# A change to a kernel

A Trainium2 kernel in raw Bass. Each change is traced through the code before it is run; then its result is given, and at the end why.

## The inputs

From the reference program:

~~~python
D_MODEL = 1024
BATCH = 1
SEQ = 2048
DEPTH = 1
HEAD_DIM = 64
ATTN_WIDTH = D_MODEL // 2
N_HEADS = ATTN_WIDTH // HEAD_DIM
N_KV_HEADS = 2
KV_GROUP = N_HEADS // N_KV_HEADS
KV_WIDTH = N_KV_HEADS * HEAD_DIM
WINDOW = 128
ATTN_BLOCK = 128
ROPE_THETA = 10000.0
NEG_INF = -1e30
LRU_WIDTH = D_MODEL - ATTN_WIDTH
LRU_BLOCKS = 8
LRU_BLOCK_DIM = LRU_WIDTH // LRU_BLOCKS
CONV_WIDTH = 4
LRU_C = 8.0
MIX_WIDTH = ATTN_WIDTH + LRU_WIDTH
IN_WIDTH = ATTN_WIDTH + 2 * KV_WIDTH + 2 * LRU_WIDTH
N_EXPERTS = 64
TOP_K = 8
N_GROUPS = 8
TOPK_GROUPS = 4
D_EXPERT = D_MODEL // 4
ROUTED_SCALE = 2.5
MOE_BLOCK = 128
ALPHA = (2.0 * DEPTH) ** 0.25
BETA = (8.0 * DEPTH) ** -0.25
NORM_EPS = 1e-5
kernel_name = "hymba_swa_rglru_moe_deepnorm"
_drawn_inputs = setup_inputs
def setup_inputs(seed: int = 0) -> dict:
    key = jax.random.key(seed)
    ks = jax.random.split(key, 32)
    L = DEPTH
    f32 = jnp.float32
    def nrm(k, shape, scale):
        return jax.random.normal(k, shape, f32) * scale
    u = jax.random.uniform(ks[8], (L, LRU_WIDTH), f32, minval=0.9, maxval=0.999)
    s = u ** (1.0 / LRU_C)
    lam = jnp.log(s) - jnp.log1p(-s)
    return {
        "x": nrm(ks[0], (BATCH, SEQ, D_MODEL), 1.0),
        "w_in": nrm(ks[1], (L, D_MODEL, IN_WIDTH), D_MODEL ** -0.5),
        "conv_w": nrm(ks[2], (L, CONV_WIDTH, LRU_WIDTH), CONV_WIDTH ** -0.5),
        "conv_b": nrm(ks[3], (L, LRU_WIDTH), 0.02),
        "w_rg": nrm(ks[4], (L, LRU_BLOCKS, LRU_BLOCK_DIM, LRU_BLOCK_DIM), LRU_BLOCK_DIM ** -0.5),
        "b_rg": nrm(ks[5], (L, LRU_WIDTH), 0.02),
        "w_ig": nrm(ks[6], (L, LRU_BLOCKS, LRU_BLOCK_DIM, LRU_BLOCK_DIM), LRU_BLOCK_DIM ** -0.5),
        "b_ig": nrm(ks[7], (L, LRU_WIDTH), 0.02),
        "lam": lam,
        "sinks": nrm(ks[9], (L, N_HEADS), 0.5),
        "g_attn": 1.0 + nrm(ks[10], (L, ATTN_WIDTH), 0.02),
        "g_lru": 1.0 + nrm(ks[11], (L, LRU_WIDTH), 0.02),
        "w_out": nrm(ks[12], (L, MIX_WIDTH, D_MODEL), MIX_WIDTH ** -0.5 * BETA),
        "ln1_g": 1.0 + nrm(ks[13], (L, D_MODEL), 0.02),
        "ln1_b": nrm(ks[14], (L, D_MODEL), 0.02),
        "w_router": nrm(ks[15], (L, D_MODEL, N_EXPERTS), D_MODEL ** -0.5),
        "e_bias": nrm(ks[16], (L, N_EXPERTS), 0.01),
        "w_gate": nrm(ks[17], (L, N_EXPERTS, D_MODEL, D_EXPERT), D_MODEL ** -0.5),
        "w_up": nrm(ks[18], (L, N_EXPERTS, D_MODEL, D_EXPERT), D_MODEL ** -0.5),
        "w_down": nrm(ks[19], (L, N_EXPERTS, D_EXPERT, D_MODEL), D_EXPERT ** -0.5 * BETA),
        "ws_gate": nrm(ks[20], (L, D_MODEL, D_EXPERT), D_MODEL ** -0.5),
        "ws_up": nrm(ks[21], (L, D_MODEL, D_EXPERT), D_MODEL ** -0.5),
        "ws_down": nrm(ks[22], (L, D_EXPERT, D_MODEL), D_EXPERT ** -0.5 * BETA),
        "ln2_g": 1.0 + nrm(ks[23], (L, D_MODEL), 0.02),
        "ln2_b": nrm(ks[24], (L, D_MODEL), 0.02),
    }
def setup_inputs(seed=0):
    import zlib
    import numpy as np
    out = dict(_drawn_inputs(seed))
    spreads = {}
    factors = {'b_rg': 4.924, 'b_ig': 4.215, 'sinks': 4.88, 'ln2_g': 2.912, 'ln2_b': 2.849}
    for name, (base, spread) in spreads.items():
        noise = np.random.default_rng([zlib.crc32(name.encode()), seed]).standard_normal(out[name].shape)
        drawn = base * np.exp(spread * noise) if base else spread * noise
        out[name] = __import__('jax').numpy.asarray(drawn.astype(out[name].dtype))
    for name, factor in factors.items():
        out[name] = (out[name] * factor).astype(out[name].dtype)
    return out
~~~

## The kernel

This version passes the check below. Parts that the changes do not touch are left out, as marked.

~~~python
from contextlib import ExitStack
import numpy as np
import concourse.bass as bass
from concourse import mybir
P = 128
D = 1024
SEQ = 2048
TILES = SEQ // P
KC = D // P
HD = 64
HEADS = 8
KVH = 2
# ... lines 13 to 20 left out
GROUPS = TILES // GROUP
EXPERTS = 64
TOP_K = 8
# ... lines 24 to 26 left out
FE = 256
ROUTED_SCALE = 2.5
BLOCKS = SEQ * TOP_K // P + EXPERTS
ROW_W = D + EXPERTS
ROWS = SEQ + P
# ... lines 32 to 36 left out
AHEAD = 4
TURN = 4
WORDS = BLOCKS + AHEAD
NEXT_BIT, RANK_BIT, FIRST_BIT = 6, 12, 19
F = mybir.dt.float32
# ... lines 42 to 48 left out
    def __init__(self, sem, per_turn, lead=0):
        self.sem, self.per_turn, self.lead = sem, per_turn, lead
# ... lines 51 to 55 left out
    def __init__(self, ctx, nc, name, shape, uses, sem, lead=0):
# ... lines 57 to 65 left out
def numbered(names, banks):
    return {n: (banks[i % len(banks)], i // len(banks)) for i, n in enumerate(names)}
def bcast(ap, axis, n):
    pairs = [list(x) for x in ap.ap]
    pairs.insert(axis, [0, n])
    return bass.AP(tensor=ap.tensor, offset=ap.offset, ap=pairs)
def mixer(nc, passed, x, w_in, conv_w, conv_b, w_rg, b_rg, w_ig, b_ig, lam, sinks, g_attn, g_lru,
          ident_h, cos_h, sin_h, mask_h, maskf_h, mixed, ssa, ssl):
    spent = []
    with ExitStack() as ctx:
        def sb(name, shape, dt=F):
            return ctx.enter_context(nc.sbuf_tensor(name, shape, dt))
        def sem(name, per_turn=1):
            spent.append(nc.alloc_semaphore(name=name))
            return Marks(spent[-1], per_turn)
        win = sb("win", [P, KC, IN_W])
        xs = [sb(f"xs{i}", [P, D]) for i in range(GROUP)]
# ... lines 83 to 100 left out
        sp = sb("sp", [P, 8, LC])
        nsink = sb("nsink", [P, HEADS])
        first = sb("first", [P, GROUPS])
        tiny = sb("tiny", [P, 1])
        ones = sb("ones", [P, 1])
# ... lines 106 to 112 left out
        S = sb("S", [P, HEADS, P])
# ... lines 114 to 141 left out
        consts_in = sem("consts_in", 0)
# ... lines 143 to 146 left out
        zeroed = sem("zeroed", 0)
# ... lines 148 to 178 left out
        def _(sp_):
# ... lines 180 to 184 left out
            with nc.allow_non_contiguous_dma("small constants"):
                sp_.dma_start(cos[:], cos_h.rearrange("(n p) d -> p n d", p=P)).then_inc(consts_in.sem, 16)
                sp_.dma_start(sin[:], sin_h.rearrange("(n p) d -> p n d", p=P)).then_inc(consts_in.sem, 16)
                sp_.dma_start(low[:], mask_h).then_inc(consts_in.sem, 16)
                sp_.dma_start(keep[:], maskf_h).then_inc(consts_in.sem, 16)
                sp_.dma_start(cw[:], conv_w[0].rearrange("k (c p) -> p k c", p=P)).then_inc(consts_in.sem, 16)
                for dst, v in ((cb, conv_b), (brg, b_rg), (big, b_ig), (gat, g_attn), (glr, g_lru)):
                    sp_.dma_start(dst, v[0].rearrange("(c p) -> p c", p=P)).then_inc(consts_in.sem, 16)
                sp_.dma_start(nsink[:], bcast(sinks[0], 0, P)).then_inc(consts_in.sem, 16)
                sp_.wait_ge(zeroed.sem, 2)
                for w_, t_ in ((w_rg, wr), (w_ig, wi)):
                    wv = w_[0].rearrange("(c h) i j -> h i c j", h=2)
                    for h in range(2):
                        sp_.dma_start(t_[h * HD:(h + 1) * HD, :, h * HD:(h + 1) * HD], wv[h]).then_inc(consts_in.sem, 16)
            sp_.wait_ge(consts_in.sem, 16 * N_CONST + 32)
# ... lines 200 to 204 left out
            def load_x(t, g):
# ... lines 206 to 208 left out
                with sp_.If(g < GROUPS - 1):
                    row = nc.s_assert_within(((g + 2) & (GROUPS - 1)) * GT + t * P, 0, SEQ - P,
# ... lines 211 to 237 left out
        def _(pool):
            nc.gpsimd.memset(wr[:], 0.0).then_inc(zeroed.sem, 1)
            nc.gpsimd.memset(wi[:], 0.0).then_inc(zeroed.sem, 1)
            pool.wait_ge(zeroed.sem, 2)
# ... lines 242 to 245 left out
            nc.gpsimd.memset(tiny[:], 1e-30).then_inc(zeroed.sem, 1)
            nc.gpsimd.memset(ones[:], 1.0).then_inc(zeroed.sem, 1)
            nc.gpsimd.memset(first[:, 1:], 0.0).then_inc(zeroed.sem, 1)
            nc.gpsimd.memset(first[:, 0:1], NEG).then_inc(zeroed.sem, 1)
# ... lines 250 to 264 left out
        def _(act):
# ... lines 266 to 274 left out
            act.wait_ge(zeroed.sem, 6)
# ... lines 276 to 290 left out
            def prev_scores(t, g, halves=range(2)):
                for r in halves:
                    psS.full.wait(act, g, 2 * t + r + 1)
                    carry_wait(act, passed)
                    bias = first[:, bass.ds(g, 1)] if t == 0 else 0.0
# ... lines 296 to 319 left out
            with act.Fori(0, GROUPS) as g:
# ... lines 321 to 325 left out
                act.wait_ge(consts_in.sem, 16 * N_CONST + 32)
# ... lines 327 to 367 left out
        def _(dve):
            dve.wait_ge(consts_in.sem, 16 * N_CONST + 32)
# ... lines 370 to 378 left out
            def rope_part(part, t, g):
                name, lo, nh = (("q", 0, HEADS), ("kv", HEADS, KVH))[part]
# ... lines 381 to 387 left out
                r0 = R0[:, lo:lo + nh, :].rearrange("p h (s d) -> p h s d", s=2)
                r1 = R1[:, lo:lo + nh, :].rearrange("p h (s d) -> p h s d", s=2)
# ... lines 390 to 413 left out
            def current(t, g, r):
                prev_s.wait(dve, g, 2 * t + r + 1)
                carry_wait(dve, passed)
                nc.vector.copy_predicated(heads_of[r], bcast(bcast(low[:], 1, 2), 1, KVH),
                                          psS.tile[:, :, :, P:2 * P]).then_inc(psS.done.sem, 1)
            def scores_max(t, g):
# ... lines 420 to 426 left out
                nc.vector.tensor_tensor(ds, nm, nsink[:], ALU.subtract).then_inc(ds_s.sem, 1)
# ... lines 428 to 432 left out
            def evac_p(t, g):
                b, u = T[f"p{t}"]
                b.wait_full(dve, g, u)
                nc.vector.tensor_tensor(PTc[:], b.tile[:], bcast(keep[:, 0, :], 1, HEADS), ALU.mult)
                nc.vector.tensor_tensor(PTp[:], b.tile[:], bcast(keep[:, 1, :], 1, HEADS), ALU.mult).then_inc(b.done.sem, 1)
            def evac_o(t, g):
# ... lines 439 to 442 left out
                nc.vector.tensor_tensor(O[:].rearrange("p (h d) -> p h d", h=HEADS),
                                        b.tile[:].rearrange("p (h d) -> p h d", h=HEADS),
                                        bcast(rden, 2, HD), ALU.mult).then_inc(b.done.sem, 1)
            def evac_ot(t, g):
# ... lines 447 to 452 left out
                nc.vector.tensor_tensor(MT[t % 2][:], b.tile[:, 0:4, :], bcast(gat, 2, P), ALU.mult).then_inc(b.done.sem, 1)
            with dve.Fori(0, GROUPS) as g:
# ... lines 455 to 517 left out
                nc.vector.tensor_tensor(XC[:], XC[:], bcast(glr, 2, GT), ALU.mult).then_inc(lrT_s.sem, 1)
# ... lines 519 to 523 left out
        def _(pe):
# ... lines 525 to 607 left out
            with pe.Fori(0, GROUPS) as g:
# ... lines 609 to 616 left out
                pe.wait_ge(consts_in.sem, 16 * N_CONST + 32)
# ... lines 618 to 632 left out
                for t in range(1, GROUP):
                    for n, ks in enumerate((early, late)):
# ... lines 635 to 659 left out
                for t in range(GROUP):
                    for c in (0, LC - 1):
                        m = nc.tensor.matmul(b.tile[:, t:t + 1], A2[:, c, t * P:(t + 1) * P], ones[:, 0:1],
# ... lines 663 to 671 left out
    def wait(self, eng, sem, behind=0, per=1, of=None):
# ... lines 673 to 708 left out
def output_and_route(nc, passed, x, w_out, ln1_g, ln1_b, w_router, e_bias, ident_h, before_h, mixed, ssa, ssl,
                     htab, hT_d, mask, cum, raw_gu, prefetch, row_out, hT_out, spent):
    with ExitStack() as ctx:
        def sb(name, shape, dt=F):
            return ctx.enter_context(nc.sbuf_tensor(name, shape, dt))
        def ps(name, shape):
            return ctx.enter_context(nc.psum_tensor(name, shape, F))
        def sem(name):
            return ctx.enter_context(nc.semaphore(name))
        wo = raw_gu[:].rearrange("p s k n -> p (s k n)").rearrange("p (k n) -> p k n", n=D)
        wo_hi = sb("wo_hi", [P, KC, D], FR)
        wo_lo = sb("wo_lo", [P, KC, D], FR)
        wr = sb("wrouter", [P, KC, EXPERTS])
        ident = sb("ident2", [P, P])
        before = sb("before", [P, EGROUPS, EGROUPS])
        gain = sb("gain1", [P, D])
        bias = sb("bias1", [P, D])
# ... lines 726 to 730 left out
        xt = [sb(f"xt{i}", [P, D]) for i in range(2)]
        mT_hi = [sb(f"mT_hi{i}", [P, KC, P], FR) for i in range(2)]
        mT_lo = [sb(f"mT_lo{i}", [P, KC, P], FR) for i in range(2)]
        xa = sb("xa", [P, D])
        z = sb("z", [P, D])
        zn = sb("zn", [P, D])
        row = [sb(f"row{i}", [P, ROW_W]) for i in range(2)]
# ... lines 738 to 762 left out
        consts_in = sem("consts2_in")
# ... lines 764 to 791 left out
        def _(sp):
# ... lines 793 to 802 left out
            def stores(s):
                s.wait(sp, w_s)
                carry_wait(sp, passed)
                sp.dma_start(htab[bass.ds(s.n * P, P), :], row[s.slot][:]).then_inc(row_out[s.slot], 16)
                s.wait(sp, hT_s)
                carry_wait(sp, passed)
                sp.dma_start(hT_d[bass.ds(s.n, 1)].rearrange("a p k t -> p (a k) t"),
                             hT[s.slot][:]).then_inc(hT_out[s.slot], 16)
# ... lines 811 to 821 left out
        def _(pool):
            nc.gpsimd.memset(eps[:], EPS).then_inc(consts_set, 1)
            nc.gpsimd.memset(nhalf[:], -0.5).then_inc(consts_set, 1)
            nc.gpsimd.memset(cum[:, 0, :], 0.0).then_inc(consts_set, 1)
# ... lines 826 to 833 left out
            def low(s):
                s.wait(pool, mhi_s)
                carry_wait(pool, passed)
                nc.gpsimd.tensor_tensor(mT_lo[s.slot][:], mT[s.slot][:], mT_hi[s.slot][:], ALU.subtract).then_inc(mlo_s, 1)
            two_deep(pool, TILES, low, rsqrt)
        @block.scalar
        def _(act):
            with nc.allow_non_contiguous_dma("small constants"):
                act.dma_start(wr[:], w_router[0].rearrange("(k p) n -> p k n", p=P)).then_inc(consts_in, 16)
                act.dma_start(ident[:], ident_h).then_inc(consts_in, 16)
                act.dma_start(before[:], bcast(before_h, 0, P)).then_inc(consts_in, 16)
                act.dma_start(gain[:], bcast(ln1_g[0], 0, P)).then_inc(consts_in, 16)
                act.dma_start(bias[:], bcast(ln1_b[0], 0, P)).then_inc(consts_in, 16)
                act.dma_start(ebias[:], bcast(e_bias[0], 0, P)).then_inc(consts_in, 16)
# ... lines 848 to 850 left out
            def high(s):
                s.wait_slot(act, mixed_in, per=16)
                if not isinstance(s.n, int) or s.n >= 2:
                    act.wait_ge(proj_s, (s.n - 1) * 2)
                nc.scalar.activation(mT_hi[s.slot][:], mT[s.slot][:], ACT.Copy).then_inc(mhi_s, 1)
            for c in range(KC):
                act.wait_ge(wo_in[c // 2], 16)
                nc.scalar.activation(wo_hi[:, c, :], wo[:, c, :], ACT.Copy).then_inc(wohi_s, 1)
                if c == 0:
                    high(Step(0, 0))
            def head(s):
                if not (isinstance(s.n, int) and s.n == TILES - 1):
                    high(s.next())
# ... lines 864 to 869 left out
            def turned(s):
                s.wait(act, hTps_s)
                act.wait_ge(hT_out[s.slot], 16 * s.turn)
# ... lines 873 to 879 left out
        def _(dve):
# ... lines 881 to 883 left out
            for c in range(KC):
                dve.wait_ge(wohi_s, c + 1)
                nc.vector.tensor_tensor(wo_lo[:, c, :], wo[:, c, :], wo_hi[:, c, :], ALU.subtract).then_inc(wolo_s, 1)
            dve.wait_ge(consts_in, 16 * 6)
# ... lines 888 to 910 left out
            def gain_bias(s):
                s.wait(dve, zn_s)
                dve.wait_ge(row_out[s.slot], 16 * s.turn)
                nc.vector.tensor_tensor(row[s.slot][:, 0:D], zn[:], gain[:], ALU.mult).then_inc(zg_s, 1)
                s.wait(dve, zg_s)
                nc.vector.tensor_tensor(row[s.slot][:, 0:D], row[s.slot][:, 0:D], bias[:], ALU.add).then_inc(h_s, 1)
            def chain(s, done):
                def link(ins):
                    nonlocal done
                    done += 1
                    ins.then_inc(topk_s, 1)
                    dve.wait_ge(topk_s, s.n * TOPK_STEPS + done)
                    return done
# ... lines 924 to 932 left out
            def group_order(s):
                link = chain(s, 2)
                link(nc.vector.tensor_tensor(gs[:], g8[:, :, 0], g8[:, :, 1], ALU.add))
                gj = bcast(gs[:], 1, EGROUPS)
                gi = bcast(gs[:], 2, EGROUPS)
# ... lines 938 to 941 left out
            def choose(s):
# ... lines 943 to 946 left out
                link(nc.vector.tensor_tensor(msel[:].rearrange("p (g e) -> p g e", g=EGROUPS),
                                             sel[:].rearrange("p (g e) -> p g e", g=EGROUPS),
                                             bcast(gm[:], 2, EG_SIZE), ALU.mult))
                link(nc.vector.tensor_tensor(msel[:].rearrange("p (g e) -> p g e", g=EGROUPS),
                                             msel[:].rearrange("p (g e) -> p g e", g=EGROUPS),
                                             bcast(gneg[:], 2, EG_SIZE), ALU.add))
# ... lines 953 to 958 left out
                nc.vector.tensor_tensor(cum[:, bass.ds(s.n + 1, 1), :].rearrange("p a e -> p (a e)"),
                                        cum[:, bass.ds(s.n, 1), :].rearrange("p a e -> p (a e)"), m, ALU.add).then_inc(wt_s, 1)
# ... lines 961 to 966 left out
                nc.vector.tensor_scalar(row[s.slot][:, D:ROW_W], wts[:], wrec[:], ROUTED_SCALE,
# ... lines 968 to 970 left out
        def _(pe):
# ... lines 972 to 980 left out
            def half(s, acc, k0, h):
                for n, (left, right) in enumerate(((mT_hi, wo_hi), (mT_hi, wo_lo), (mT_lo, wo_hi))):
                    if n == 2 and k0 == 0 and h == 0:
                        s.wait(pe, mlo_s)
                    for k in range(4):
                        m = nc.tensor.matmul(acc[:, h, :], left[s.slot][:, k0 + k, :], right[:, k0 + k, h * 512:(h + 1) * 512],
# ... lines 987 to 990 left out
            def turn(s):
                pe.wait_ge(consts_in, 16 * 6)
# ... lines 993 to 1004 left out
def place_and_share(nc, ident_h, tri_h, token_h, blockno_h, iota_h, pad_h, mask, cum, dpf, dbf, tv, table, n_turns, idx,
                    shared_in, raw_gu, raw_d, htab, hT_d, acc, prefetch_first, prefetch_second, row_out, hT_out):
    with ExitStack() as ctx:
        def sb(name, shape, dt=F):
            return ctx.enter_context(nc.sbuf_tensor(name, shape, dt))
        def ps(name, shape):
            return ctx.enter_context(nc.psum_tensor(name, shape, F))
        def sem(name):
            return ctx.enter_context(nc.semaphore(name))
        BF = mybir.dt.bfloat16
        s_gu = sb("s_gu", [P, 2, KC, 2 * FE], FR)
        s_d = sb("s_d", [P, 2, FE // P, D], FR)
        tri = sb("tri", [P, P], BF)
        ones = sb("ones3", [P, P], BF)
        maskb = sb("maskb", [P, TILES, EXPERTS], BF)
        cumb = sb("cumb", [P, TILES + 1, EXPERTS], BF)
        trif = sb("trif", [P, P])
        ident = sb("ident3", [P, P])
        token = sb("token", [P, TILES])
        blockno = sb("blockno", [P, 2])
        iota = sb("iota", [P, BLOCKS])
        pad = sb("pad", [P, 1])
# ... lines 1027 to 1029 left out
        one = sb("one", [P, EXPERTS])
# ... lines 1031 to 1046 left out
        hT_lo = [sb(f"hT_lo{i}", [P, KC, P], FR) for i in range(2)]
        h = [sb(f"h4_{i}", [P, D]) for i in range(2)]
        sg = sb("sg", [P, FE])
        H = [sb(f"H4_{i}", [P, FE]) for i in range(2)]
        HT_hi = sb("HT4_hi", [P, FE // P, P], FR)
        HT_lo = sb("HT4_lo", [P, FE // P, P], FR)
        out = [sb(f"out4_{i}", [P, D]) for i in range(2)]
        OP = [sb(f"OP{i}", [P, TOP_K, P], FR) for i in range(2)]
# ... lines 1055 to 1061 stand in the diff
        psG = [ps(f"psG{i}", [P, 2 * FE]) for i in range(2)]
        psH = ps("psH", [P, 512])
        psY = ps("psY", [P, 2, 512])
        consts_in = sem("consts3_in")
        late_in = sem("late3_in")
        seq = sem("place_seq")
# ... lines 1068 to 1073 stand in the diff
        row_s = sem("row_s")
        shared_hi_s = sem("shared_hi_s")
        shared_lo_s = sem("shared_lo_s")
        pads_out = sem("pads_out")
        hThi_s = sem("hThi4_s")
        hTlo_s = sem("hTlo4_s")
        hT_in = [sem(f"hT4_in{i}") for i in range(2)]
# ... lines 1081 to 1092 left out
        idx_s = sem("idx_s")
        gu_pieces = [(raw_gu[:, 1, 2 * c:2 * c + 2, :], s_gu[:, 0, 2 * c:2 * c + 2, :], s_gu[:, 1, 2 * c:2 * c + 2, :]) for c in range(KC // 2)]
        d_pieces = [(raw_d[:, 1, c, :], s_d[:, 0, c, :], s_d[:, 1, c, :]) for c in range(FE // P)]
        PIECES = len(gu_pieces) + len(d_pieces)
        block = ctx.enter_context(nc.Block())
        @block.sync
        def _(sp):
            def load_hT(n):
                sp.wait_ge(hT_out[n % 2], 16 * (n // 2 + 1))
                if n >= 2:
                    sp.wait_ge(hTlo_s, n - 1)
                sp.dma_start(hT[n % 2][:], hT_d[n]).then_inc(hT_in[n % 2], 16)
            def load_h(n):
                sp.wait_ge(row_out[n % 2], 16 * (n // 2 + 1))
                if n >= 2:
                    sp.wait_ge(out_s, n - 1)
                sp.dma_start(h[n % 2][:], htab[n * P:(n + 1) * P, 0:D]).then_inc(h_in[n % 2], 16)
            def store(n):
                sp.wait_ge(out_s, n + 1)
# ... lines 1112 to 1126 stand in the diff
            sp.wait_ge(shared_hi_s, PIECES)
            sp.wait_ge(shared_lo_s, PIECES)
            prefetch_second(sp)
            for n in range(TILES):
                store(n)
                if n + 2 < TILES:
                    load_h(n + 2)
                if n + 4 < TILES:
# ... lines 1135 to 1152 stand in the diff
                if n >= 2:
                    act.wait_ge(gu_s, n - 1)
                nc.scalar.activation(hT_hi[n % 2][:], hT[n % 2][:], ACT.Copy).then_inc(hThi_s, 1)
            def silu(n):
                act.wait_ge(gu_s, n + 1)
                if n:
                    act.wait_ge(H_s, n)
                nc.scalar.activation(sg[:], psG[n % 2][:, 0:FE], ACT.Silu).then_inc(silu_s, 1)
            def high_HT(n):
                act.wait_ge(HTps_s, n + 1)
# ... lines 1163 to 1172 stand in the diff
            silu(0)
            for n in range(TILES):
                if n + 2 < TILES:
                    high(n + 2)
                if n + 1 < TILES:
                    silu(n + 1)
                high_HT(n)
        @block.vector
        def _(dve):
            done = [0]
            def link(ins):
                done[0] += 1
                ins.then_inc(seq, 1)
                dve.wait_ge(seq, done[0])
            def low(n):
                dve.wait_ge(hThi_s, n + 1)
                nc.vector.tensor_tensor(hT_lo[n % 2][:], hT[n % 2][:], hT_hi[n % 2][:], ALU.subtract).then_inc(hTlo_s, 1)
# ... lines 1190 to 1194 left out
            def low_HT(n):
                dve.wait_ge(HThi_s, n + 1)
                nc.vector.tensor_tensor(HT_lo[:], psH[:, 0:FE].rearrange("p (a b) -> p a b", a=2), HT_hi[:],
                                        ALU.subtract).then_inc(HTlo_s, 1)
            def one_hot(n):
                if n >= 2:
                    dve.wait_ge(disp_s, n - 1)
                for k in range(TOP_K):
                    nc.vector.tensor_scalar(OP[n % 2][:, k, :], iota[:, 0:P], dpf[:, n, k:k + 1], None, ALU.is_equal)
                    last = nc.vector.tensor_scalar(OB[n % 2][:, k, :], iota[:], dbf[:, n, k:k + 1], tv[:, n, k:k + 1],
                                                   ALU.is_equal, ALU.mult)
                last.then_inc(hot_s, 1)
            def finish(n):
                dve.wait_ge(y_s, n + 1)
# ... lines 1209 to 1214 stand in the diff
            def expert_starts():
                dve.wait_ge(count_s, 1)
                link(nc.vector.tensor_scalar(nbi[:], psC[:, 0:EXPERTS], float(P - 1), None, ALU.add))
                link(nc.vector.tensor_scalar(nbj[:], nbi[:], 7, None, ALU.arith_shift_right))
                link(nc.vector.tensor_copy(nb[:], nbj[:]))
                link(nc.vector.tensor_tensor_scan(out=bend[:], data0=one[:], data1=nb[:], initial=0.0, op0=ALU.mult, op1=ALU.add))
                link(nc.vector.tensor_tensor(bs[:], bend[:], nb[:], ALU.subtract))
                link(nc.vector.tensor_scalar(bst[:], bs[:], float(P), 1.0, ALU.mult, ALU.add))
            def positions():
                dve.wait_ge(count_s, 3)
                nc.vector.tensor_tensor(dm, psRank[:], bcast(bst[:], 1, TILES), ALU.add).then_inc(dm_s, 1)
                dve.wait_ge(dm_s, 1)
                link(nc.vector.tensor_tensor(dm, dm, mask[:], ALU.mult))
                for n in range(TILES):
                    last = nc.vector.max(d8[:, n, :], dm[:, n, :])
                link(last)
                link(nc.vector.tensor_scalar(di[:], d8[:], -1.0, None, ALU.add))
                link(nc.vector.tensor_scalar(dj[:], di[:], P - 1, None, ALU.bitwise_and))
# ... lines 1233 to 1245 stand in the diff
                link(nc.vector.tensor_reduce(be[:, 0, j:j + 1], cmp[:], AX.X, ALU.add))
                link(nc.vector.tensor_scalar(cmp[:], bs[:], bclamp[:, j:j + 1], None, ALU.is_le))
                link(nc.vector.tensor_tensor(cmp[:], cmp[:], used[:], ALU.mult))
                link(nc.vector.tensor_reduce(be[:, 1, j:j + 1], cmp[:], AX.X, ALU.add))
                link(nc.vector.tensor_scalar(cmp[:], rank[:], be[:, 1, j:j + 1], None, ALU.is_le))
                link(nc.vector.tensor_reduce(be[:, 2, j:j + 1], cmp[:], AX.X, ALU.add))
                link(nc.vector.tensor_scalar(cmp[:], bs[:], blockno[:, j:j + 1], None, ALU.is_equal))
# ... lines 1253 to 1261 left out
                                                        op0=ALU.mult, op1=ALU.add))
                nc.vector.scalar_tensor_tensor(out=code[:], in0=be[:, 3, :], scalar=float(1 << FIRST_BIT), in1=at,
                                               op0=ALU.mult, op1=ALU.add).then_inc(be_s, 1)
            def write_table():
                dve.wait_ge(row_s, 2)
                nc.vector.tensor_copy(table[:, 0:WORDS], psC[0:1, 0:WORDS])
                nc.vector.memset(table[:, WORDS:WORDS + W_SLOTS], 0)
# ... lines 1269 to 1285 stand in the diff
                    low(n + 2)
                if n + 1 < TILES:
                    product(n + 1)
                low_HT(n)
                one_hot(n)
                finish(n)
                if n == 4:
                    ranks_of_used()
                elif n in (5, 6):
                    block_words(n - 5)
                elif n == 7:
                    codes()
                elif n == 9:
# ... lines 1299 to 1321 stand in the diff
                            pe.wait_ge((shared_hi_s, None, shared_lo_s)[part], k // 2 + 1)
                        m = nc.tensor.matmul(psG[n % 2][:], left[n % 2][:, k, :], s_gu[:, right, k, :],
# ... lines 1324 to 1330 stand in the diff
                for c in range(2):
                    m = nc.tensor.transpose(psH[:, c * P:(c + 1) * P], H[n % 2][:, c * P:(c + 1) * P], ident[:])
                m.then_inc(HTps_s, 1)
# ... lines 1334 to 1340 stand in the diff
                    m = nc.tensor.matmul(psD[:, 0:BLOCKS], OP[n % 2][:, k, :], OB[n % 2][:, k, :], start=False, stop=False,
                                         skip_group_check=True)
                m.then_inc(disp_s, 1)
            def down(n):
                if n:
                    pe.wait_ge(out_s, n)
                else:
                    pe.wait_ge(shared_hi_s, PIECES)
                    pe.wait_ge(shared_lo_s, PIECES)
                pe.wait_ge(HThi_s, n + 1)
                for hf in range(2):
                    for part, (left, right) in enumerate(((HT_hi, 0), (HT_hi, 1), (HT_lo, 0))):
                        if part == 2 and hf == 0:
                            pe.wait_ge(HTlo_s, n + 1)
                        for c in range(2):
                            m = nc.tensor.matmul(psY[:, hf, :], left[:, c, :], s_d[:, right, c, hf * 512:(hf + 1) * 512],
# ... lines 1357 to 1371 left out
            nc.tensor.matmul(psD[:, 0:BLOCKS], zr[:, 0:P], zr[:], start=False, stop=True, skip_group_check=True).then_inc(disp_s, 1)
# ... lines 1373 to 1375 left out
def experts(nc, passed, w_gate, w_up, w_down, ident_h, htab, acc, table, n_turns, idx, wgu, wd, loaded):
    with ExitStack() as ctx:
        def sb(name, shape, dt=F):
            return ctx.enter_context(nc.sbuf_tensor(name, shape, dt))
        def ps(name, shape):
            return ctx.enter_context(nc.psum_tensor(name, shape, F))
        def sem(name):
            return ctx.enter_context(nc.semaphore(name))
# ... lines 1384 to 1386 left out
        d_hi = sb("d_hi", [P, 2, FE // P, D], FR)
        d_lo = sb("d_lo", [P, 2, FE // P, D], FR)
        ident = sb("ident5", [P, P])
        xg = [sb(f"xg{i}", [P, ROW_W]) for i in range(2)]
# ... lines 1391 to 1397 left out
        y = [sb(f"y5_{i}", [P, D]) for i in range(2)]
# ... lines 1399 to 1427 left out
        def load(eng, ap, high):
            _, v = nc.values_load_multi_w_load_instructions(
                ap, engines=[eng.engine], min_val=0, max_val=high,
                skip_runtime_bounds_check_because="the tables hold block counts and expert numbers clamped on the chip")
            return v
        def within(v, low, high):
            return nc.s_assert_within(v, low, high, skip_runtime_bounds_check_because="the table's fields have these ranges")
        class Entry:
# ... lines 1436 to 1445 left out
            def first(self):
                return self.word >> FIRST_BIT
        def entries(eng, first, n):
            ap = table[0:1, first:first + n] if isinstance(first, int) else table[0:1, bass.ds(first, n)]
            return [Entry(v) for v in load(eng, ap, (1 << FIRST_BIT + 1) - 1)]
        GU_SPLITS = 2
        def parts(raw, slot):
            def piece(t, at, k):
                return t[:, bass.ds(at, 1) if not isinstance(at, int) else slice(at, at + 1), k, :].rearrange("p a k n -> p (a k) n")
            for t, hi, lo, k in ((wgu, gu_hi, gu_lo, slice(0, HALF)), (wgu, gu_hi, gu_lo, slice(HALF, KC)),
                                 (wd, d_hi, d_lo, slice(0, FE // P))):
                yield piece(t, raw, k), piece(hi, slot, k), piece(lo, slot, k)
        def when_first(eng, entry, body):
            with eng.If(entry.first() > 0):
# ... lines 1460 to 1466 left out
        def turns(eng, body):
            nt = eng.value_load(n_turns[0:1, 0:1], min_val=0, max_val=BLOCKS // TURN)
            with eng.Fori(0, BLOCKS // TURN) as i:
# ... lines 1470 to 1475 left out
        def _(sp):
            with sp.Fori(0, EXPERTS // W_SLOTS - 1) as i:
                for s in range(W_SLOTS):
                    e = i * W_SLOTS + W_SLOTS + s
                    before = sp.value_load(table[0:1, bass.ds(e + WORDS, 1)], min_val=0, max_val=EXPERTS)
# ... lines 1481 to 1493 left out
        def _(pool):
            def gather(b, slot, nth):
                nc.gpsimd.tensor_copy(gi[slot][:], idx[:, bass.ds(b, 1)] if not isinstance(b, int) else idx[:, b:b + 1]).then_inc(gi_s, 1)
                pool.wait_ge(gi_s, nth)
                carry_wait(pool, passed)
                nc.gpsimd.indirect_dma_start(out=xg[slot][:], out_offset=None, in_=htab,
                                             in_offset=bass.IndirectOffsetOnAxis(ap=gi[slot][:, 0:1], axis=0)).then_inc(x_in[slot], 16)
            for b in range(AHEAD):
# ... lines 1502 to 1505 left out
            def body(i):
                for n, s, k in steps(i):
# ... lines 1508 to 1510 left out
                    gather(s.n + AHEAD, k, s.n + AHEAD + 1)
                    nc.gpsimd.tensor_copy(si[k][:], idx[:, bass.ds(s.n, 1)]).then_inc(si_s, 1)
# ... lines 1513 to 1517 left out
                    nc.gpsimd.indirect_dma_start(out=acc, out_offset=bass.IndirectOffsetOnAxis(ap=si[k][:, 0:1], axis=0),
                                                 in_=y[k][:], in_offset=None, compute_op=ALU.add).then_inc(added[k], 16)
            nt = turns(pool, body)
            for k in range(2):
                pool.wait_ge(added[k], nt * (16 * TURN // 2))
                pool.wait_ge(x_in[k], nt * (16 * TURN // 2) + 16 * AHEAD // 2)
            carry_wait(pool, passed)
        @block.scalar
        def _(act):
# ... lines 1527 to 1531 left out
            def high(src, dst, done):
                carry_wait(act, passed)
                nc.scalar.activation(dst, src, ACT.Copy).then_inc(done, 1)
# ... lines 1535 to 1538 left out
            pieces = list(parts(within(e & 1, 0, 1), 0))
            for src, hi, lo in pieces[0:2]:
                high(src, hi, guhi_s)
            def split_gate_up(entry, before):
# ... lines 1543 to 1547 left out
                for src, hi, lo in list(parts(within(e & 1, 0, 1), 1 - entry.slot()))[0:2]:
                    high(src, hi, guhi_s)
            def split_down(entry, before):
# ... lines 1551 to 1554 left out
                for src, hi, lo in list(parts(within(e & 1, 0, 1), 1 - entry.slot()))[2:]:
                    high(src, hi, dhi_s)
# ... lines 1557 to 1562 left out
            high(*pieces[2][0:2], dhi_s)
# ... lines 1564 to 1582 left out
        def _(dve):
            def evac_x(h, nth, slot):
                dve.wait_ge(xhi_s[h], nth)
                at = slice(h * HALF, (h + 1) * HALF)
                nc.vector.tensor_tensor(xT_lo[slot][:, at, :], psX[h][:], xT_hi[slot][:, at, :], ALU.subtract).then_inc(xlo_s[h], 1)
            def low(n, src, hi, dst):
                nc.vector.tensor_tensor(dst, src, hi, ALU.subtract).then_inc(dlo_s if n == 2 else gulo_s, 1)
            block0, block1 = entries(dve, 0, 2)
            pieces = list(parts(within(block0.expert() & 1, 0, 1), 0))
            def split_first(n):
                dve.wait_ge(*((dhi_s, 1) if n == 2 else (guhi_s, n + 1)))
                carry_wait(dve, passed)
                low(n, *pieces[n])
            split_first(0)
            split_first(1)
            def split(entry, n):
                raw = within(entry.next() & 1, 0, 1)
                src, hi, lo = list(parts(raw, 1 - entry.slot()))[n]
# ... lines 1601 to 1605 left out
                low(n, src, hi, lo)
            def pair_weight(entry, slot, gathered):
                dve.wait_ge(x_in[slot], gathered * 16)
                carry_wait(dve, passed)
                nc.vector.tensor_copy(pairw[slot][:], xg[slot][:, bass.ds(entry.expert() + D, 1)]).then_inc(pairw_s, 1)
# ... lines 1611 to 1630 left out
            def body(i):
                nexts = entries(dve, i * TURN + 1, TURN + 1)
                for n, s, k in steps(i):
                    s.wait(dve, HThi_s)
                    nc.vector.tensor_tensor(HT_lo[:], psH[:, 0:FE].rearrange("p (a b) -> p a b", a=2), HT_hi[:],
                                            ALU.subtract).then_inc(HTlo_s, 1)
# ... lines 1637 to 1649 left out
        def _(pe):
# ... lines 1651 to 1655 left out
            def gate_up_high(nth, slot, entry):
# ... lines 1657 to 1663 left out
                for n, right in enumerate((gu_hi, gu_lo)):
# ... lines 1665 to 1698 left out
            def body(i):
                words = entries(pe, i * TURN, TURN + 2)
                for n, s, k in steps(i):
# ... lines 1702 to 1709 left out
                    for h in range(2):
                        for part, (left, right) in enumerate(((HT_hi, d_hi), (HT_hi, d_lo), (HT_lo, d_hi))):
# ... lines 1712 to 1731 left out
def final_norm(nc, passed, ln2_g, ln2_b, acc, out):
    PAIRS = TILES // 2
    with ExitStack() as ctx:
        def sb(name, shape, dt=F):
            return ctx.enter_context(nc.sbuf_tensor(name, shape, dt))
        def sem(name):
            return ctx.enter_context(nc.semaphore(name))
        gain = sb("gain6", [P, D])
        bias = sb("bias6", [P, D])
        nhalf = sb("nhalf6", [P, 1])
        z = sb("z6", [P, TILES, D])
        o = sb("o6", [P, TILES, D])
        junk = sb("junk6", [P, D])
# ... lines 1745 to 1753 left out
        gain_ps = ctx.enter_context(nc.psum_tensor("gain6_ps", [P, D], F))
        bias_ps = ctx.enter_context(nc.psum_tensor("bias6_ps", [P, D], F))
# ... lines 1756 to 1774 left out
        def _(sp):
            for t in range(TILES):
                sp.dma_start(z[:, t, :], acc[t * P:(t + 1) * P, :]).then_inc(z_in[t], 16)
# ... lines 1778 to 1782 left out
        def _(pool):
# ... lines 1784 to 1786 left out
            def link(ins):
                done[0] += 1
                ins.then_inc(small_s, 1)
                pool.wait_ge(small_s, done[0])
# ... lines 1791 to 1798 left out
            def odd_mean(g):
                pool.wait_ge(total_s, g + 1)
                nc.gpsimd.tensor_scalar(nmean[:, g:g + 1], total[:, g:g + 1], -1.0 / D, None, ALU.mult).then_inc(nmean_s, 1)
            def odd(g):
                pool.wait_ge(square_s, g + 1)
                pool.wait_ge(nmean_s, g + 1)
                link(nc.gpsimd.tensor_scalar(ve[:, 2 * g + 1:2 * g + 2], square[:, g:g + 1], 1.0 / D, EPS, ALU.mult, ALU.add))
# ... lines 1806 to 1819 left out
        def _(act):
            with nc.allow_non_contiguous_dma("small constants"):
                act.dma_start(gain[:], bcast(ln2_g[0], 0, P)).then_inc(gain_in, 16)
                act.dma_start(bias[:], bcast(ln2_b[0], 0, P)).then_inc(bias_in, 16)
# ... lines 1824 to 1875 left out
def decoder_layer(nc, x, w_in, conv_w, conv_b, w_rg, b_rg, w_ig, b_ig, lam, sinks, g_attn, g_lru, w_out,
                  ln1_g, ln1_b, w_router, e_bias, w_gate, w_up, w_down, ws_gate, ws_up, ws_down, ln2_g, ln2_b,
                  ident_h, cos_h, sin_h, mask_h, maskf_h, before_h, tri_h, token_h, blockno_h, iota_h, pad_h, out):
    mixed = nc.dram_tensor("mixed", [TILES, P, KC, P], F).ap()
    htab = nc.dram_tensor("htab", [ROWS, ROW_W], F).ap()
    hT_d = nc.dram_tensor("hT_d", [TILES, P, KC, P], F).ap()
    acc = nc.dram_tensor("acc", [ROWS, D], F).ap()
    with ExitStack() as ctx:
        def sb(name, shape, dt=F):
            return ctx.enter_context(nc.sbuf_tensor(name, shape, dt))
        ssa = sb("ssa", [P, TILES])
        ssl = sb("ssl", [P, TILES])
        idx = sb("idx", [P, WORDS], I32)
        table = sb("table", [1, WORDS + W_SLOTS + EXPERTS], I32)
# ... lines 1890 to 1894 left out
        raw_d = sb("raw_d", [P, W_SLOTS, FE // P, D])
        loaded = [ctx.enter_context(nc.semaphore(n)) for n in ("gate_in", "up_in", "down_in")]
        shared_in = ctx.enter_context(nc.semaphore("shared_in"))
        row_out = [ctx.enter_context(nc.semaphore(f"row_out{i}")) for i in range(2)]
        hT_out = [ctx.enter_context(nc.semaphore(f"hT_out{i}")) for i in range(2)]
# ... lines 1900 to 1907 left out
        with ExitStack() as routing:
            def sbr(name, shape):
                return routing.enter_context(nc.sbuf_tensor(name, shape, F))
            mask = sbr("mask", [P, TILES, EXPERTS])
            cum = sbr("cum", [P, TILES + 1, EXPERTS])
# ... lines 1913 to 1915 left out
            output_and_route(nc, passed, x, w_out, ln1_g, ln1_b, w_router, e_bias, ident_h, before_h, mixed,
                             ssa[:], ssl[:], htab, hT_d, mask, cum, raw_gu, prefetch_shared, row_out, hT_out, spent)
            place_and_share(nc, ident_h, tri_h, token_h, blockno_h, iota_h, pad_h, mask, cum, dpf, dbf, tv, table, n_turns, idx,
                            shared_in, raw_gu, raw_d, htab, hT_d, acc, prefetch_first, prefetch_second, row_out, hT_out)
        experts(nc, passed, w_gate, w_up, w_down, ident_h, htab, acc, table, n_turns, idx, raw_gu, raw_d, loaded)
        final_norm(nc, passed, ln2_g, ln2_b, acc, out)
def shape_constants():
    f = np.float32
    inv = (10000.0 ** (-np.arange(0, HD, 2) / HD)).astype(f)
    ang = np.arange(SEQ, dtype=f)[:, None] * inv[None, :]
# ... lines 1926 to 1928 left out
    return {
# ... lines 1930 to 1935 left out
        "tri_h": np.stack([i[:, None] < i[None, :], np.ones((P, P), bool)], 1).astype(f),
        "token_h": (np.arange(TILES)[None, :] * P + i[:, None] - SEQ).astype(f),
        "blockno_h": np.stack([i, i + P], 1).astype(f),
        "iota_h": np.arange(BLOCKS, dtype=f),
        "pad_h": (SEQ + i)[:, None].astype(f),
# ... lines 1941 to 1944 left out
_OUTS = [((1, SEQ, D), "float32")]
def kernel(**inputs):
# ... lines 1947 to 1957 left out
    for i, (shape, dtype) in enumerate(_OUTS):
# ... lines 1959 to 1964 left out
~~~

## The check

Each version is built for the chip and then run in the instruction-level simulator with its race detector on. The run must end, and the outputs must be finite and agree with the reference within bounds. A version can fail by a data race, a semaphore race, a deadlock, NaN or inf, wrong values, a read of memory that it has not written, or a refusal by the build. The simulator fills memory that was never written with NaN and refuses most reads of bytes that still belong to an earlier tile.

## Change 1, to the kernel above

~~~diff
--- before.py
+++ after.py
@@ -1055,7 +1055,7 @@
         OB = [sb(f"OB{i}", [P, TOP_K, BLOCKS], FR) for i in range(2)]
         zr = sb("zr", [P, BLOCKS], FR)
         dm = out[1][:].rearrange("p (t e) -> p t e", e=EXPERTS)
-        zeros = cum[:, 0, :]
+        zeros = out[0]
         psRank = ps("psRank", [P, TILES, EXPERTS])
         psD = psRank[:, 0:8, :].rearrange("p t e -> p (t e)")
         psC = ps("psC", [P, 512])
@@ -1068,6 +1068,7 @@
         cast_s = sem("cast_s")
         tri_s = sem("tri_s")
         zr_s = sem("zr_s")
+        zeroed = sem("zeroed4")
         count_s = sem("count_s")
         dm_s = sem("dm_s")
         be_s = sem("be_s")
@@ -1112,15 +1113,14 @@
                 sp.dma_start(acc[n * P:(n + 1) * P, :], out[n % 2][:]).then_inc(acc_out[n % 2], 16)
             load_hT(0)
             sp.dma_start(trif[:], tri_h[:, 0, :]).then_inc(consts_in, 16)
-            sp.dma_start(token[:], token_h).then_inc(consts_in, 16)
+            load_hT(1)
             sp.dma_start(ident[:], ident_h).then_inc(consts_in, 16)
-            load_hT(1)
             load_h(0)
             load_h(1)
-            sp.dma_start(htab[SEQ:ROWS, :].rearrange("p (a b) -> p a b", b=EXPERTS),
-                         bcast(zeros, 1, ROW_W // EXPERTS)).then_inc(pads_out, 16)
-            sp.dma_start(acc[SEQ:ROWS, :].rearrange("p (a b) -> p a b", b=EXPERTS),
-                         bcast(zeros, 1, D // EXPERTS)).then_inc(pads_out, 16)
+            sp.wait_ge(zeroed, 1)
+            sp.dma_start(htab[SEQ:ROWS, 0:D], zeros[:]).then_inc(pads_out, 16)
+            sp.dma_start(htab[SEQ:ROWS, D:ROW_W], zeros[:, 0:EXPERTS]).then_inc(pads_out, 16)
+            sp.dma_start(acc[SEQ:ROWS, :], zeros[:]).then_inc(pads_out, 16)
             prefetch_first(sp)
             load_hT(2)
             load_hT(3)
@@ -1135,18 +1135,19 @@
                     load_hT(n + 4)
             for k in range(2):
                 sp.wait_ge(acc_out[k], 16 * TILES // 2)
-            sp.wait_ge(pads_out, 32)
+            sp.wait_ge(pads_out, 48)
         @block.gpsimd
         def _(pool):
-            for n, (raw, hi, lo) in enumerate(gu_pieces + d_pieces):
-                pool.wait_ge(shared_hi_s, n + 1)
-                nc.gpsimd.tensor_tensor(lo, raw, hi, ALU.subtract).then_inc(shared_lo_s, 1)
-            pool.wait_ge(shared_lo_s, PIECES)
+            pool.dma_start(token[:], token_h).then_inc(late_in, 16)
+            pool.dma_start(iota[:], bcast(iota_h, 0, P)).then_inc(late_in, 16)
+            pool.dma_start(blockno[:], blockno_h).then_inc(late_in, 16)
+            pool.dma_start(pad[:], pad_h).then_inc(late_in, 16)
+            for k in range(2):
+                pool.wait_ge(row_out[k], 16 * TILES // 2)
+                pool.wait_ge(hT_out[k], 16 * TILES // 2)
+            nc.gpsimd.memset(zeros[:], 0.0).then_inc(zeroed, 1)
         @block.scalar
         def _(act):
-            act.dma_start(iota[:], bcast(iota_h, 0, P)).then_inc(late_in, 16)
-            act.dma_start(blockno[:], blockno_h).then_inc(late_in, 16)
-            act.dma_start(pad[:], pad_h).then_inc(late_in, 16)
             nc.scalar.activation(cumb[:], cum[:], ACT.Copy).then_inc(cast_s, 1)
             def high(n):
                 act.wait_ge(hT_in[n % 2], 16 * (n // 2 + 1))
@@ -1163,10 +1164,11 @@
                 if n:
                     act.wait_ge(y_s, n)
                 nc.scalar.activation(HT_hi[:], psH[:, 0:FE].rearrange("p (a b) -> p a b", a=2), ACT.Copy).then_inc(HThi_s, 1)
-            high(0)
             act.wait_ge(shared_in, 16 * 3)
-            for raw, hi, lo in gu_pieces:
+            for n, (raw, hi, lo) in enumerate(gu_pieces):
                 nc.scalar.activation(hi, raw, ACT.Copy).then_inc(shared_hi_s, 1)
+                if n == 1:
+                    high(0)
             high(1)
             for raw, hi, lo in d_pieces:
                 nc.scalar.activation(hi, raw, ACT.Copy).then_inc(shared_hi_s, 1)
@@ -1209,6 +1211,8 @@
                 dve.wait_ge(h_in[n % 2], 16 * (n // 2 + 1))
                 if n >= 2:
                     dve.wait_ge(acc_out[n % 2], 16 * (n // 2))
+                elif n == 0:
+                    dve.wait_ge(pads_out, 48)
                 nc.vector.scalar_tensor_tensor(out=out[n % 2][:], in0=h[n % 2][:], scalar=ALPHA,
                                                in1=psY[:].rearrange("p a b -> p (a b)"),
                                                op0=ALU.mult, op1=ALU.add).then_inc(out_s, 1)
@@ -1233,13 +1237,13 @@
                 link(nc.vector.tensor_copy(dpf[:], dj[:]))
                 link(nc.vector.tensor_scalar(dj[:], di[:], 7, None, ALU.arith_shift_right))
                 link(nc.vector.tensor_copy(dbf[:], dj[:]))
-                dve.wait_ge(consts_in, 48)
+                dve.wait_ge(late_in, 64)
                 link(nc.vector.tensor_tensor(tv[:], bcast(token[:], 2, 8), dpf[:], ALU.subtract))
             def ranks_of_used():
                 link(nc.vector.tensor_scalar(used[:], nb[:], 0.0, None, ALU.is_gt))
                 link(nc.vector.tensor_tensor_scan(out=rank[:], data0=one[:], data1=used[:], initial=0.0, op0=ALU.mult, op1=ALU.add))
                 link(nc.vector.tensor_scalar(last_block[:, 0:1], bend[:, EXPERTS - 1:EXPERTS], -1.0, None, ALU.add))
-                dve.wait_ge(late_in, 48)
+                dve.wait_ge(late_in, 64)
                 link(nc.vector.tensor_scalar(bclamp[:], blockno[:], last_block[:, 0:1], None, ALU.min))
             def block_words(j):
                 link(nc.vector.tensor_scalar(cmp[:], bend[:], bclamp[:, j:j + 1], None, ALU.is_le))
@@ -1269,17 +1273,28 @@
                 nc.vector.tensor_copy(table[:, WORDS + W_SLOTS:], rank[0:1, :])
                 link(nc.vector.tensor_scalar(rowi[:, 0:1], bend[0:1, EXPERTS - 1:EXPERTS], TURN - 1.0, None, ALU.add))
                 link(nc.vector.tensor_scalar(n_turns[:, 0:1], rowi[:, 0:1], TURN.bit_length() - 1, None, ALU.arith_shift_right))
+            def split_low(pieces, first):
+                for n, (raw, hi, lo) in enumerate(pieces):
+                    dve.wait_ge(shared_hi_s, first + n + 1)
+                    nc.vector.tensor_tensor(lo, raw, hi, ALU.subtract).then_inc(shared_lo_s, 1)
             nc.vector.tensor_copy(maskb[:], mask[:]).then_inc(cast_s, 1)
             nc.vector.memset(ones[:], 1.0).then_inc(cast_s, 1)
-            link(nc.vector.memset(one[:], 1.0))
+            nc.vector.memset(one[:], 1.0).then_inc(zr_s, 1)
+            dve.wait_ge(consts_in, 32)
+            nc.vector.tensor_copy(tri[:], trif[:]).then_inc(tri_s, 1)
+            dve.wait_ge(zr_s, 1)
+            expert_starts()
             low(0)
-            expert_starts()
-            dve.wait_ge(consts_in, 48)
-            nc.vector.tensor_copy(tri[:], trif[:]).then_inc(tri_s, 1)
-            nc.vector.tensor_copy(zr[:].rearrange("p (a b) -> p a b", b=EXPERTS), bcast(zeros, 1, BLOCKS // EXPERTS)).then_inc(zr_s, 1)
+            for k in range(2):
+                dve.wait_ge(row_out[k], 16 * TILES // 2)
+                dve.wait_ge(hT_out[k], 16 * TILES // 2)
+            dve.wait_ge(zeroed, 1)
+            nc.vector.tensor_copy(zr[:], zeros[:, 0:BLOCKS]).then_inc(zr_s, 1)
+            split_low(gu_pieces, 0)
+            positions()
             low(1)
-            positions()
-            dve.wait_ge(late_in, 48)
+            split_low(d_pieces, len(gu_pieces))
+            dve.wait_ge(late_in, 64)
             product(0)
             for n in range(TILES):
                 if n + 2 < TILES:
@@ -1299,23 +1314,26 @@
                     write_table()
             dve.wait_ge(disp_s, TILES + 1)
             nc.vector.tensor_scalar(idx[:, 0:BLOCKS], psD[:, 0:BLOCKS], pad[:], None, ALU.add).then_inc(idx_s, 1)
-            nc.vector.tensor_scalar(idx[:, BLOCKS:WORDS], zeros[:, 0:AHEAD], pad[:], None, ALU.add).then_inc(idx_s, 1)
+            nc.vector.tensor_scalar(idx[:, BLOCKS:WORDS], zr[:, 0:AHEAD], pad[:], None, ALU.add).then_inc(idx_s, 1)
         @block.tensor
         def _(pe):
             pe.wait_ge(cast_s, 3)
             nc.tensor.matmul(psC[:, 0:EXPERTS], ones[:], cumb[:, TILES, :], start=True, stop=True).then_inc(count_s, 1)
-            pe.wait_ge(tri_s, 1)
-            for hf in range(2):
-                t8 = slice(hf * 8, hf * 8 + 8)
-                o = psRank[:, t8, :].rearrange("p t e -> p (t e)")
-                nc.tensor.matmul(o, tri[:], maskb[:, t8, :].rearrange("p t e -> p (t e)"), start=True, stop=False)
-                nc.tensor.matmul(o, ones[:], cumb[:, t8, :].rearrange("p t e -> p (t e)"), start=False, stop=True).then_inc(count_s, 1)
+            def row_ranks():
+                pe.wait_ge(tri_s, 1)
+                for hf in range(2):
+                    t8 = slice(hf * 8, hf * 8 + 8)
+                    o = psRank[:, t8, :].rearrange("p t e -> p (t e)")
+                    nc.tensor.matmul(o, tri[:], maskb[:, t8, :].rearrange("p t e -> p (t e)"), start=True, stop=False)
+                    nc.tensor.matmul(o, ones[:], cumb[:, t8, :].rearrange("p t e -> p (t e)"), start=False, stop=True).then_inc(count_s, 1)
             def gate_up(n):
                 pe.wait_ge(hThi_s, n + 1)
                 if n >= 2:
                     pe.wait_ge(H_s, n - 1)
                 for part, (left, right) in enumerate(((hT_hi, 0), (hT_lo, 0), (hT_hi, 1))):
                     if part == 1:
+                        if n == 0:
+                            row_ranks()
                         pe.wait_ge(hTlo_s, n + 1)
                     for k in range(KC):
                         if n == 0 and k % 2 == 0 and part != 1:
@@ -1324,7 +1342,7 @@
                                              start=(part == 0 and k == 0), stop=(part == 2 and k == KC - 1))
                 m.then_inc(gu_s, 1)
             def turn_H(n):
-                pe.wait_ge(consts_in, 48)
+                pe.wait_ge(consts_in, 32)
                 pe.wait_ge(H_s, n + 1)
                 if n:
                     pe.wait_ge(HTlo_s, n)
@@ -1334,7 +1352,7 @@
             def dispatch(n):
                 if n == 0:
                     pe.wait_ge(dm_s, 1)
-                    pe.wait_ge(zr_s, 1)
+                    pe.wait_ge(zr_s, 2)
                     nc.tensor.matmul(psD[:, 0:BLOCKS], zr[:, 0:P], zr[:], start=True, stop=False, skip_group_check=True)
                 pe.wait_ge(hot_s, n + 1)
                 for k in range(TOP_K):
~~~

### Trace

1. Hunks in order.
- `zeros` is renamed from `cum[:, 0, :]` to the whole tensor `out[0]` (128 x 1024 fp32).
- A semaphore `zeroed4` is added.
- SP: the token load leaves `consts_in`, `load_hT(1)` moves ahead of the ident load, SP waits for `zeroed`, and the pads become three DMAs from `out[0]`; the closing wait becomes 48.
- Pool: the six subtractions go; four small loads on `late_in`, waits on `row_out` and `hT_out`, and the memset of `zeros` come.
- ACT: three loads go, and `high(0)` moves behind gate/up piece 1.
- DVE: `finish(0)` waits for the pads, `late_in` becomes 64, `split_low` is new, the start is reordered, and the last `idx` columns read `zr`.
- PE: `row_ranks` moves inside `gate_up(0)`, `consts_in` becomes 32, and `zr_s` becomes 2.

2. Who writes `zeros` before it is read? Pool's `nc.gpsimd.memset(zeros[:], 0.0).then_inc(zeroed, 1)` writes all 1024 columns. SP has `sp.wait_ge(zeroed, 1)` before the three pad DMAs. DVE has `dve.wait_ge(zeroed, 1)` before `tensor_copy(zr[:], zeros[:, 0:BLOCKS])`. BLOCKS = 2048*8/128 + 64 = 192, inside 1024. No reader is ahead of the memset.

3. Could the memset hit bytes that the earlier phase's stores still read? `out[0]` lies high in the stack, perhaps over `row` or the earlier `hT`. Stores 0..15 alternate two slots, so each of `row_out` and `hT_out` ends at 8*16 = 128. Pool waits for 16*TILES//2 = 128 on all four. That is the full total, so by the Trainium skill's rule that only the full DMA increment means all data has landed, all those stores are complete. DVE waits likewise before writing `zr` and, later, `dm` in `out[1]`.

4. Do the pads cover the right bytes? Columns 0:1024 and 1024:1088 of `htab` rows 2048..2175, then 1024 columns of `acc`. ROW_W = 1088, so the cover is exact and shapes match. Last dims are contiguous.

5. `out[0]` is overwritten by `finish(0)`. The branch `elif n == 0: dve.wait_ge(pads_out, 48)` comes before that write; three DMAs give 48. The `zr` copy is earlier on DVE, and its completion is known through PE's `zr_s` wait of 2, which precedes the y of block 0 only if dispatch(0) precedes it. Does the write-after-read rest on that? No: between the two, `positions` waits on `seq`, which DVE instructions later than the copy raise, and that covers the copy. `finish(1)` writes `out[1]`, whose `dm` readers in `positions` were awaited through `link(last)`.

6. Late reads of `zr`: `idx[:, BLOCKS:WORDS]` reads `zr[:, 0:AHEAD]`, four columns. Before it stands `dve.wait_ge(disp_s, TILES + 1)`; PE raises that after `pe.wait_ge(zr_s, 2)`. Hence the copy is complete, and nothing printed rewrites `zr`. The value is 0, and pad gives SEQ + p, as before. The FR operand is read by DVE elsewhere too (`hT_hi` in `low`), so the dtype is one this kernel uses.

7. Counts on `zr_s`: the `one` memset makes 1, DVE waits for 1, and the copy makes 2. The only printed incrementers are these two, both on DVE and ordered by the wait, so 2 cannot arrive without the copy. `seq` is counted by `done[0]` itself, so dropping `link` from the memset shifts nothing.

8. `consts_in` now has trif and ident, 32 in total; DVE and PE wait for 32, the full sum. `late_in` has token, iota, blockno and pad, all from Pool, 64 in total; `tv` in `positions`, `bclamp` and the wait ahead of `product(0)` use 64. Each wait needs the complete sum, so no partial mix can satisfy it. Could a left-out line still wait for 48? The left-out PE lines are not shown; a 48 on `consts_in` there would hang, but all printed ones were changed.

9. Do the Pool loads touch live bytes? They start at the block's head. Before `token` come `s_gu` 32768, `s_d` 16384, `tri` and `ones` 512, `maskb` 2048, `cumb` 2176, `trif` and `ident` 1024 bytes: 54912. `wo_hi` and `wo_lo` hold 65536 bytes at the same place if both stacks start alike, so these loads fall over `wo_lo`, which is read by PE of the ended block and not by any store. The Trainium skill does not state what a block's end orders; ACT's iota load in the old text depended on it equally, without a wait of its own.

10. Deadlock test, from the head. ACT: cumb, `shared_in`, pieces 0 and 1, `high(0)` (needs `hT_in[0]`, SP's first DMA), pieces 2 and 3, `high(1)`, d pieces, `silu(0)` on `gu_s` 1. PE: the psC matmul needs `cast_s` 3 (cumb, maskb, ones), all unconditional. DVE: `tri` needs `consts_in` 32, `expert_starts` needs `count_s` 1, `low(0)` needs `hThi_s` 1. None needs a later item of DVE.

11. Next, PE `gate_up(0)`: part 0 needs `shared_hi_s` 1..4 at k = 0, 2, 4, 6, from ACT; then `row_ranks` needs `tri_s` 1, done; then `hTlo_s` 1, done by `low(0)`; part 2 needs `shared_lo_s` 1..4, which DVE's `split_low(gu_pieces, 0)` gives before `positions`. `positions` needs `count_s` 3, raised by `row_ranks` before part 1. So there is no cycle: DVE waits on PE only for part 0, which needs ACT alone. `low(1)` needs `hThi_s` 2 from ACT, whose `high(1)` waits only for its load.

12. SP: it stops at `zeroed`, which Pool gives after DMAs of the earlier phase. `load_hT(2)` needs `hTlo_s` 1, `load_hT(3)` needs 2; both from DVE without SP's later work. `shared_lo_s` 6 comes from the d split, which waits on `shared_hi_s` 5 and 6. `pads_out` for `finish(0)` is before all that on SP. A middle trip, n = 8, has unchanged waits; at n = 15 only the stores drain, and SP waits for `acc_out` 128 and `pads_out` 48.

13. `split_low` operands: raw fp32, hi FR, lo FR, all SBUF starting at partition 0, so no different-quadrant pair. It reads after `shared_hi_s`, itself behind `shared_in`. `prefetch_second` overwrites raw slot 1 only after both counts reach 6. Is the order of pieces right? ACT emits gu 0..3 then d 0..1, and DVE asks for 1..4 then 5, 6.

14. PSUM: `row_ranks` writes two 512-column halves of `psRank` while the `psG[0]` group is open. Does its `start=True` clear that group's bits? The skill limits the clear to the bank written; `psG[0]` is a separate 512-column tensor, a bank of its own. `psD` shares the first `psRank` bank, and `dispatch(0)` waits for `dm_s` 1, after DVE's read. `expert_starts` reads `psC`, another bank.

15. Weighing: no printed line yields a failure. The riskiest access is the reuse of `out[0]` as zero source; `dve.wait_ge(pads_out, 48)` closes it against `finish(0)` and Pool's four waits against the earlier stores. The residue is unseen lines with old counts. The forecast is that the version passes.

Verdict before the run: it passes the check (chance of passing: 84 in 100).

### Result

The version passed the check. It also gave the right result on a Trainium2 chip.

## Why change 1 passed

A near version failed with a data race:

~~~text
RaceCondition: Single-core race (core 0)
WRITE(zr) without proper synchronization with prior op READ(row1) that updates row_out1 to 128, but this WRITE only waited on row_out1 >= 112. The prior op is SDMA packets on HWDGE queue of SP (qSPDynamicHW) engines 0,1,2,3,4,5,6,7,8,9,10,11,12,13,14,15 (#140 on engine 0).
Prior Instruction I-1758 :  SP DMACopy out=[dt.float32@htab_set+2088960:[[1088, 128], [1, 1088]]] in=[dt.float32@row1_set:[[1088, 128], [1, 1088]]] queue=qSPDynamicHW mode=Copy oob_is_err=True cce_op=AluOpType.bypass single_packet=False ant_dge_precooked=True  update:S[row_out1]+=16
[cut]
~~~

From that version to this one:

~~~diff
--- before.py
+++ after.py
@@ -1143,4 +1143,7 @@
             pool.dma_start(blockno[:], blockno_h).then_inc(late_in, 16)
             pool.dma_start(pad[:], pad_h).then_inc(late_in, 16)
+            for k in range(2):
+                pool.wait_ge(row_out[k], 16 * TILES // 2)
+                pool.wait_ge(hT_out[k], 16 * TILES // 2)
             nc.gpsimd.memset(zeros[:], 0.0).then_inc(zeroed, 1)
         @block.scalar
@@ -1278,6 +1281,4 @@
             nc.vector.memset(ones[:], 1.0).then_inc(cast_s, 1)
             nc.vector.memset(one[:], 1.0).then_inc(zr_s, 1)
-            dve.wait_ge(zeroed, 1)
-            nc.vector.tensor_copy(zr[:], zeros[:, 0:BLOCKS]).then_inc(zr_s, 1)
             dve.wait_ge(consts_in, 32)
             nc.vector.tensor_copy(tri[:], trif[:]).then_inc(tri_s, 1)
@@ -1285,4 +1286,9 @@
             expert_starts()
             low(0)
+            for k in range(2):
+                dve.wait_ge(row_out[k], 16 * TILES // 2)
+                dve.wait_ge(hT_out[k], 16 * TILES // 2)
+            dve.wait_ge(zeroed, 1)
+            nc.vector.tensor_copy(zr[:], zeros[:, 0:BLOCKS]).then_inc(zr_s, 1)
             split_low(gu_pieces, 0)
             positions()
~~~

The place that could most easily have broken is the reuse of bytes that the previous phase's last stores still read. In the near version `zr` is written near the head of DVE's stream, ahead of its `consts_in` wait, and `zeros = out[0]` by Pool. The near version's message names the pair for `zr`: the DVE write meets the SP store I-1758 reading `row1`. Its offset 2088960 / 1088 = 1920 = 15 * 128, so it is tile 15's store, the one that raises `row_out1` to 128. The write "only waited on row_out1 >= 112", which fits `dve.wait_ge(row_out[s.slot], 16 * s.turn)` in `gain_bias` at turn 7 (likely).

There DVE waited for `zeroed`, but Pool raised it without waiting on any store, so that order proved nothing about tile 15.

This version puts `row_out[k]` and `hT_out[k]` waits at 16*TILES//2 = 128 before the memset, and the same four before `tensor_copy(zr[:], zeros[:, 0:BLOCKS])`. Eight stores of 16 per slot give 128, so each wait needs every store. The skill's DMA page states that only the full increment means all the data has landed; the overlap comes from the message. The repair also moves the copy behind the `consts_in` wait, `expert_starts` and `low(0)`. Whether Pool's waits alone or the move alone would suffice was not run. `dve.wait_ge(pads_out, 48)` guards the other end, before `finish(0)` overwrites the zeros.

The trace in hindsight. The forecast was right. Step 3 decided it: the four waits at 128 stand before both the memset and the `zr` copy.

Step 11 is false in "DVE waits on PE only for part 0, which needs ACT alone": `expert_starts` also waits for `count_s` 1 from the psC matmul, and `count_s` 3 needs `row_ranks`, which waits for DVE's own `tri_s`. The psC matmul needs only ACT's `cumb` cast and two DVE instructions ahead of `expert_starts`, and `tri_s` comes from a DVE copy issued earlier, so no cycle arises.

Step 15 ranked `out[0]` as riskiest; the near run's named access is `zr` over `row1`, which step 3 covered in half a sentence.

Step 13's claim about `prefetch_second`, step 9's stack start and the PE order in steps 5 and 11 rest on left-out lines. The pass settles the doubt in step 8 about an old count of 48. Step 12's "unchanged waits" at n = 8 holds for SP but not for PE: `turn_H` waits for `consts_in` 32 in place of 48 on every trip, which is harmless because 32 is now the full sum.

To carry over. When a change moves a first write to the start of a phase whose buffers reuse the previous phase's memory, check that the writing engine, or a semaphore it waits on, is behind the full count of the last stores that read those bytes, here 128 and not 112.
